# A change to a kernel

A Trainium2 kernel in raw Bass. Each change is traced through the code before it is run; then its result is given, and at the end why.

## The inputs

From the reference program:

~~~python
D_MODEL = 1024
BATCH = 1
SEQ = 512
DEPTH = 1
CHUNK = 64
GROUP_W = 512
N_GROUPS = 3
D_MIX = N_GROUPS * GROUP_W
H_A = 4
DH_A = GROUP_W // H_A
CONV_K = 4
POOL_WINDOWS = (2, 4, 8, 16)
N_POOL = len(POOL_WINDOWS)
DC_B = GROUP_W // N_POOL
H_C = 4
DH_C = GROUP_W // H_C
N_MEM = 256
EPS = 1e-6
_SIZES = (2 * GROUP_W, GROUP_W, GROUP_W, GROUP_W, 2 * H_A, GROUP_W, GROUP_W, GROUP_W, GROUP_W)
N_IN = sum(_SIZES)
_OFFS = tuple(int(v) for v in np.cumsum(_SIZES)[:-1])
SG_CHUNK = 128
SG_WIDTH = D_MODEL
SG_GROUPS = 8
SG_GROUP_DIM = SG_WIDTH // SG_GROUPS
GLA_HEADS = 4
GLA_KEY_DIM = D_MODEL // 2
GLA_VAL_DIM = D_MODEL
GLA_HEAD_K = GLA_KEY_DIM // GLA_HEADS
GLA_HEAD_V = GLA_VAL_DIM // GLA_HEADS
GLA_GATE_RANK = 16
GLA_GATE_TEMP = 16.0
GLA_CHUNK = 64
D_FF = 4 * D_MODEL
LN_EPS = 1e-5
DEEPNORM_ALPHA = (2.0 * DEPTH) ** 0.25
DEEPNORM_BETA = (8.0 * DEPTH) ** -0.25
D_IN = sum(SPLITS)
SPLIT_POINTS = [int(s) for s in np.cumsum(SPLITS)[:-1]]
def setup_inputs(seed=0):
    out = dict(first_inputs(seed))
    for name, value in second_inputs(seed + 1).items():
        if name != "x":
            out[name + "_2"] = value
    return out
def setup_inputs(seed=0):
    import zlib
    import numpy as np
    out = dict(_drawn_inputs(seed))
    spreads = {}
    factors = {'conv_b': 8.0,
     'mem_norm_g': 8.0,
     'b_in_2': 6.169,
     'sg_ln_g_2': 53.465,
     'sg_ln_b_2': 200.0,
     'sg_b_s_2': 6.223,
     'gla_w_gate2_2': 3.219,
     'gla_b_gate_2': 7.963,
     'gla_norm_g_2': 6.806,
     'ln1_b_2': 2.818,
     'ln2_b_2': 2.738,
     'pool_scale': 2.736,
     'mlstm_norm_g': 2.744}
    for name, (base, spread) in spreads.items():
        noise = np.random.default_rng([zlib.crc32(name.encode()), seed]).standard_normal(out[name].shape)
        drawn = base * np.exp(spread * noise) if base else spread * noise
        out[name] = __import__('jax').numpy.asarray(drawn.astype(out[name].dtype))
    for name, factor in factors.items():
        out[name] = (out[name] * factor).astype(out[name].dtype)
    return out
~~~

## The kernel

This version passes the check below. Parts that the changes do not touch are left out, as marked.

~~~python
import numpy as np
P = 128
S = 512
D = 1024
TT = S // P
KC = D // P
NMEM = 256
MT = NMEM // P
H = 4
GW = 512
RMS_EPS = 1e-6
LN_EPS = 1e-5
# ... lines 13 to 15 left out
LEVELS = 7
# ... lines 17 to 61 left out
def two_blocks(nc, a, out, x1_spill):
# ... lines 63 to 87 left out
    RAW = [place(f"w_raw{i}", [P, 2048]) for i in range(2)]
    WH = [place(f"w_hi{i}", [P, 2048], f32r) for i in range(2)]
    WL = [place(f"w_lo{i}", [P, 2048], f32r) for i in range(2)]
    XS = top[0]
    top[0] += 32 * K1
    TH = place("act_t_hi", [P, KC, S], f32r)
    TL = place("act_t_lo", [P, KC, S], f32r)
# ... lines 95 to 102 left out
    THIN_RAW = place("thin_w_raw", [P, KC, THIN])
    THIN_W = [place(f"thin_w_hi_lo{i}", [P, KC, 2 * THIN], f32r) for i in range(2)]
    PINV = place("pool_edge", [P, 4, 16])
    NHALF = place("minus_half", [P, 16])
    SSQ = place("mean_squares", [P, 16])
# ... lines 108 to 126 left out
    WH.append(at("w_hi2", [P, 2048], A + 40 * K1, f32r))
    WL.append(at("w_lo2", [P, 2048], A + 48 * K1, f32r))
    MEMH = at("mem_t_hi", [P, KC, NMEM], XS, f32r)
    MEML = at("mem_t_lo", [P, KC, NMEM], XS + 8 * K1, f32r)
    MEM = at("mem", [P, MT, D], XS + 16 * K1)
# ... lines 132 to 154 left out
    KM = at("k_mem", [P, H, NMEM], A + 72 * K1 + 64)
    VM = at("v_mem", [P, MT, GW], A + 76 * K1 + 64)
# ... lines 157 to 159 left out
    PROB = [at(f"probs{i}", [P, H, NMEM], A + 56 * K1 + 4 * K1 * i) for i in range(2)]
# ... lines 161 to 164 left out
    U = at("u_gelu", [P, KC, S], A)
# ... lines 166 to 171 left out
    R = at("r_silu", [P, KC, S], A + 56 * K1)
# ... lines 173 to 183 left out
    L2G = at("ln2_g_all", [P, D], A + 80 * K1)
    L2B = at("ln2_b_all", [P, D], A + 84 * K1)
    F1 = at("ff_hidden", [P, 8, 2048], A + 16 * K1)
    C_NORM, C_MEMN, C_CW, C_CB, C_MN, C_PS = 0, 8, 16, 48, 56, 60
    C_B2, C_B2G, C_GN, C_LOW, C_BG = 64, 64 + 40, 64 + 56, P, P + 1
    def col(c):
        return VC[:, c:c + 1]
    ctx = ExitStack()
    with ctx:
        bank = [ctx.enter_context(nc.psum_tensor(f"bank{b}", [P, 512], f32)) for b in range(8)]
        def sem(name):
# ... lines 195 to 200 stand in the diff
        ident_in, columns_in, tables_in, masks_in, thin_in, fg_in, wg2_in = (
            sem(s + "_in") for s in ("ident", "columns", "tables", "masks", "thin", "fg", "wg2"))
        thin_hi, thin_lo = sem("thin_hi"), sem("thin_lo")
        mem_in = [sem(f"mem_in{j}") for j in range(MT)]
        x_in = [sem(f"x_in{j}") for j in range(TT)]
        poolw_in, bv_in, ws_in, sg_in, bs_in, ln1_in, ln2_in = (sem(s + "_in") for s in
                                                                ("poolw", "bv", "ws", "sg", "bs", "ln1", "ln2"))
        x1_spilled, x1_back, stored = sem("x1_spilled"), sem("x1_back"), sem("stored")
        ones_set, alt_set, zeros_set, masks_set = (sem(s) for s in ("ones_set", "alt_set", "zeros_set", "masks_set"))
        squared, rstd_done = sem("squares_summed"), sem("rstd_done")
        mem_normed, x_normed, t_hi = (sem(s) for s in ("mem_normed", "x_normed", "turned_hi"))
        softplus_done, logf_done, g_done, m_done, floor_done = (sem(s) for s in
                                                                ("softplus_done", "logf_done", "g_done", "m_done", "floor_done"))
        conv_first, qk_done = sem("conv_first_tap"), sem("qk_done")
        ml_arg, ml_exp, ml_ss, ml_h = sem("mlstm_arg"), sem("mlstm_exp"), sem("mlstm_ss"), sem("mlstm_h_done")
        max_done, probs_done = sem("softmax_max"), sem("probs_normed")
        pooled, yb_done, x1_done = sem("pooled"), sem("yb_done"), sem("x1_done")
        lg_min, lg_softplus = sem("logit_min"), sem("logit_softplus")
        lv_arg, lv_exp, lv_qk = sem("level_arg"), sem("level_exp"), sem("level_operands")
        av_gelu, vhat_done, vh_ready, ga_sig, gb_sig = (sem(s) for s in
                                                        ("av_gelu", "vhat_done", "vh_ready", "ga_sigmoid", "gb_sigmoid"))
        qc_exp, qcum_done, kd_arg, kd_exp, kd_done, etot_done = (sem("gla_" + s) for s in
                                                                ("qcum_exp", "qcum", "kdec_arg", "kdec_exp", "kdec", "exp_total"))
        m_ready = sem("m_ready")
        centered = sem("ln_centered")
        ln_var, h1_done, h2_done, f1_done = sem("ln_var"), sem("h1_done"), sem("h2_done"), sem("f1_done")
        pool_chain, dve_chain, act_chain = sem("pool_chain"), sem("dve_chain"), sem("act_chain")
# ... lines 228 to 235 left out
        def drained(eng, key):
            b, u = turn[key]
            eng.wait_ge(bank_free[b], u + 1)
# ... lines 239 to 247 left out
        ff1_0, ff2_0 = first["ff1"], first["ff2"]
        WO, WO2 = first["w_out"], first["w_out2"]
        WO_GROUPS = (0, 2, 1)
        GATES = first["q"]
        TURN_X = {2: (0, 1, 2, 3), 3: (4, 5, 6, 7)}
        ML = first["z_a"]
        AT = ML + 4
        LOW = WO + 7
        LG = LOW + 1
        LV = first["v2"]
        GO = LV + 2 * LEVELS + 4
# ... lines 259 to 265 stand in the diff
            return ("fm", steps[name][c // 2], c % 2)
        @block.tensor
        def _(pe):
            n_used = [0]
            def take(b, key):
                turn[key] = (b, uses[b])
                if uses[b]:
                    pe.wait_ge(bank_free[b], uses[b])
                uses[b] += 1
                return bank[b]
            def give(ins, key):
                ins.then_inc(bank_full[turn[key][0]], 1)
            def three(dst, lh, ll, rh, rl, start, stop):
                pe.matmul(dst, lh, rh, start=start, stop=False)
                pe.matmul(dst, lh, rl, start=False, stop=False)
# ... lines 281 to 287 stand in the diff
                    for k in range(KC):
                        if chunk_ready and t == 0:
                            chunk_ready(k)
                        last = three(dst, wh[:, k, tile_of(t)], wlo[:, k, tile_of(t)], xh[:, k, :], xl[:, k, :],
                                     k == 0, k == KC - 1)
                    give(last, key)
                    if between and t == 0:
                        between()
                b, u = turn[key]
                block_done[n] = (bank_full[b], u + 1)
            def fm_block_by_halves(n, name, done, turns):
                wh, wlo = weights(n, (WH, WL))
                pe.wait_ge(w_lo, n + 1)
                for half in range(2):
                    c = slice(half * S // 2, (half + 1) * S // 2)
                    for t in range(2):
                        key = ("fm", n, t)
                        if half == 0:
                            take(t, key)
                        for k in range(KC):
                            if t == 0 and k % 4 == 0:
                                for j in (2 * half, 2 * half + 1):
                                    drained(pe, (name, j, k // 4))
                            last = three(bank[t][:, c], wh[:, k, tile_of(t)], wlo[:, k, tile_of(t)], TH[:, k, c], TL[:, k, c],
                                         k == 0, k == KC - 1)
                            if half == 0 and (t, k) in turns:
                                turn_row(name, done, turns[t, k])
                        if half:
                            give(last, key)
                b, u = turn[key]
                block_done[n] = (bank_full[b], u + 1)
            def tm_block(n, g, groups, lhs, tiles=TT, between=None):
                wh, wlo = weights(n, (WH, WL))
                pe.wait_ge(w_lo, n + 1)
# ... lines 322 to 330 left out
                        give(last, key)
                    if between and j == 1:
                        between()
                if g == groups - 1:
                    b, u = turn[key]
                    block_done[n] = (bank_full[b], u + 1)
                else:
                    n_used[0] += 1
                    last.then_inc(w_used, 1)
                    block_done[n] = (w_used, n_used[0])
            def tm_pair(n, groups, e, own, turn_one):
# ... lines 342 to 348 stand in the diff
                        pe.wait_ge(x_lo, e + b + 1)
                    if g == 0:
                        take(2 + j, key)
                    for kk in range(4):
                        xh, xl = x[b](kk)
                        last = three(bank[2 + j][:, :], xh[:, tile_of(j)], xl[:, tile_of(j)], w[b][0][:, kk, :], w[b][1][:, kk, :],
                                     g == 0 and kk == 0, b == 1 and kk == 3)
                    if b:
                        give(last, key)
                    elif j == TT - 1:
# ... lines 359 to 366 stand in the diff
                h, l = quarters(XH[slot][:, :]), quarters(XL[slot][:, :])
                return lambda kk: (h[:, kk, :], l[:, kk, :])
            def resident(h, l, g):
                return lambda kk: (h[:, 4 * g + kk, :], l[:, 4 * g + kk, :])
            def turn_four(src, b, key):
                dst = take(b, key)
                for i in range(4):
                    last = pe.transpose(dst[:, tile_of(i)], src(i), IDENT[:, :])
                give(last, key)
            def turn_mem():
                pe.wait_ge(ident_in, 16)
                pe.wait_ge(mem_normed, MT)
                for c in range(KC):
                    b, key = 4 + c // 2, ("memT", c // 2)
                    if c % 2 == 0:
                        take(b, key)
                    for j in range(MT):
                        q = (c % 2) * NMEM + j * P
# ... lines 385 to 391 left out
            def thin(i, key, chunk_ready=None):
                pe.wait_ge(thin_lo, i + 1)
                dst = take(7, key)[0:2 * THIN, :]
                for k in range(KC):
# ... lines 396 to 398 left out
                    last = pe.matmul(dst, THIN_W[i][:, k, :], TL[:, k, :], start=False, stop=k == KC - 1)
# ... lines 400 to 461 left out
            def mem_scores(j):
                if j == 0:
                    for c in range(H):
                        drained(pe, fm_key("qc", c))
                        drained(pe, fm_key("km", c))
                for i in range(2):
                    dst = take(2 + i, ("cs", j, i))
                    for h in (2 * i, 2 * i + 1):
                        q = (h % 2) * NMEM
                        last = pe.matmul(dst[:, q:q + NMEM], QC[:, h, tile_of(j)], KM[:, h, :], start=True, stop=True)
                    give(last, ("cs", j, i))
# ... lines 473 to 476 left out
            def mem_values(j):
# ... lines 478 to 481 left out
                for h in range(H):
                    for m in range(MT):
                        last = pe.matmul(dst[:, tile_of(h)], VM[:, m, tile_of(h)], PT[j % 2][:, 2 * h + m, :],
                                         start=m == 0, stop=m == MT - 1)
# ... lines 486 to 580 left out
                    turn_four(lambda c: RES[:, j, tile_of(4 * i + c)], 6 + i, (name, j, i))
            def side(n):
                turn_x(TURN_X.get(n, ()))
                if n == GATES: thin(0, "thin_gates", lambda k: drained(pe, ("xT", k)))
                if n == LOW: thin(1, "thin_low")
                if n == GATES + 1: gates()
                if n == GATES + 5: sum_f()
                if n == GATES + 6: g_rows()
                if n == GATES + 7: m_all(0, 6); m_columns()
                if n == GATES + 8: m_all(1, 6); m_all(2, 7); m_all(3, 5)
                if 0 <= n - ML < H: mlstm_scores(n - ML)
# ... lines 592 to 599 stand in the diff
                if n == LV + 4: ws_turn()
                if 0 <= n - LV < 2 * (LEVELS + 1): gla_pairs((n - LV) // 2 - 1, (n - LV) % 2)
                if 0 <= n - SG < 4: sg_mix(n - SG)
# ... lines 603 to 608 stand in the diff
                if n not in MID:
                    side(n)
                if n + 1 in PAIRED:
                    pass
                elif n == WO + 5:
                    tm_pair(n, 3, 4, 2, lambda j: turn_row("x1T", x1_done, j))
# ... lines 615 to 623 stand in the diff
                    g = len(WO_GROUPS) if name == "w_out" else 2
                    pe.wait_ge(x_lo, i + 1 + (0 if name == "w_out" else E_WO2))
                    tm_block(n, i % g, g, staged(i % 2))
                elif blocks[n][0] == "tm":
                    tm_block(n, i % 2, 2, resident(TH, TL, i % 2), between=(lambda: side(n)) if n in MID else None)
                else:
                    fm_block(n, TH, TL, between=(lambda: side(n)) if n in MID else None)
            fm_block_by_halves(ff1_0, "h1T", h1_done, {(0, 7): 2, (1, 7): 3})
            fm_block(ff1_0 + 1, TH, TL)
            u0 = list(uses)
            with pe.Fori(0, 7) as i:
                for b in range(2):
                    n = ff1_0 + 2 + b
                    wh, wlo = weights(n, (WH, WL))
                    pe.wait_ge(w_lo, i * 2 + (n + 1))
                    for t in range(2):
                        pe.wait_ge(bank_free[t], i * 2 + (u0[t] + b))
                        for k in range(KC):
                            last = three(bank[t][:, :], wh[:, k, tile_of(t)], wlo[:, k, tile_of(t)], TH[:, k, :], TL[:, k, :],
                                         k == 0, k == KC - 1)
# ... lines 644 to 650 left out
            for half in range(2):
                n0, e0, used0 = ff2_0 + 8 * half, E_FF2 + 8 * half, n_used[0]
                def group(g, more=0):
                    wh, wlo = weights(n0 + g, (WH, WL))
                    lhs = staged(g % 2)
                    pe.wait_ge(w_lo, more + (n0 + g + 1))
# ... lines 657 to 686 left out
        def _(act):
# ... lines 688 to 692 left out
            def split(n, loads=0, more=0):
                w = blocks[n][2].shape[1] * blocks[n][2].shape[2]
                act.wait_ge(w_loaded[n % 2], loads + 16 * (n // 2 + 1))
                if n >= 2 and slot_of(n) != 2:
                    s, v = block_done[n - 2]
                    act.wait_ge(s, more + v)
                act.activation(WH[slot_of(n)][:, 0:w], RAW[n % 2][:, 0:w], ACT.Copy).then_inc(w_hi, 1)
            def split_x(slot, src):
                act.activation(XH[slot][:, :], src, ACT.Copy).then_inc(x_hi, 1)
# ... lines 702 to 704 left out
            def mean_squares(dst, src, c, before=0):
                if before:
                    act.wait_ge(squared, before)
                act.activation(dst, src, ACT.Square, scale=1 / 32, accum_out=SSQ[:, c:c + 1]).then_inc(squared, 1)
            def gates_softplus():
                drained(act, "gates")
                link(act.activation(GT1[:, :, :], G8[:, :, H:2 * H], ACT.Abs))
                link(act.activation(GT1[:, :, :], GT1[:, :, :], ACT.Exp, scale=-1.0))
                act.activation(GT1[:, :, :], GT1[:, :, :], ACT.Ln, bias=1.0).then_inc(softplus_done, 1)
            def copy_m(h):
                b = full(act, ("m_all", h))
                free(act.activation(MB[:, h, :], b[:, :], ACT.Copy), ("m_all", h))
            def den_floor():
                drained(act, "m_columns")
                act.activation(FLOOR[:, :, :], FLOOR[:, :, :], ACT.Exp, scale=-1.0).then_inc(floor_done, 1)
# ... lines 720 to 722 left out
            def softmax_exp(j):
                act.wait_ge(max_done, j + 1)
                for h in range(H):
                    b = full(act, ("cs", j, h // 2))
                    ins = act.activation(PROB[j % 2][:, h, :], b[:, (h % 2) * NMEM:(h % 2 + 1) * NMEM], ACT.Exp,
                                         bias=SMX[:, h:h + 1], scale=SCALE, accum_out=SSUM[:, h:h + 1])
                    if h % 2:
                        free(ins, ("cs", j, h // 2))
            def probs_copy(j):
                for i in range(2):
                    b = full(act, ("pT", j, i))
                    free(act.activation(PT[j % 2][:, 4 * i:4 * i + 4, :], quarters(b[:, :]), ACT.Copy), ("pT", j, i))
            def logits_softplus():
                for f, kw in ((ACT.Abs, {}), (ACT.Exp, {"scale": -1.0}), (ACT.Ln, {"bias": 1.0})):
# ... lines 737 to 745 left out
            def copy_cum():
                for h in range(H):
                    b = full(act, ("cum", h))
                    free(act.activation(CUM[:, h * S:h * S + S], b[:, :], ACT.Copy), ("cum", h))
# ... lines 750 to 752 left out
            def squares_o(j):
                if j:
                    full(act, ("oT", j - 1, 1))
                for h in range(H):
                    b = full(act, ("o2", j, h // 2))
                    act.activation(OJ[:, h * DV:h * DV + DV], b[:, (h % 2) * DV:(h % 2 + 1) * DV], ACT.Square,
                                   scale=1 / 16, accum_out=SSQ[:, 10 + h:11 + h]).then_inc(squared, 1)
            def rows_hi(name, j):
                for i in range(2):
                    b = full(act, (name, j, i))
                    act.activation(TH[:, 4 * i:4 * i + 4, tile_of(j)], quarters(b[:, :]), ACT.Copy).then_inc(t_hi, 1)
            def side(n):
                if n == 0:
                    for j in range(TT):
                        act.wait_ge(x_in[j], 16)
                        mean_squares(XN[:, j, :], RES[:, j, :], MT + j)
                if n in (2, first["u"]):
                    i = 0 if n == 2 else 1
                    act.wait_ge(thin_in, 16 * (i + 1))
                    act.activation(THIN_W[i][:, :, 0:THIN], THIN_RAW[:, :, :], ACT.Copy).then_inc(thin_hi, 1)
                for c in TURN_X.get(n, ()):
                    b = full(act, ("xT", c))
                    act.activation(TH[:, c, :], b[:, :], ACT.Copy, scale=col(C_NORM + c)).then_inc(t_hi, 1)
                if n == GATES + 4: gates_softplus()
                if n == GATES + 7: copy_m(0)
                if n == GATES + 8: copy_m(1); copy_m(2); copy_m(3); den_floor()
                if 0 <= n - ML < H: mlstm_exp(n - ML)
                if 0 <= n - AT - 1 < TT: probs_copy(n - AT - 1)
                if 0 <= n - AT < TT: softmax_exp(n - AT)
# ... lines 782 to 784 left out
                if n == GO - 3:
# ... lines 786 to 788 left out
                if n == GO - 2:
                    act.wait_ge(kd_arg, 1)
                    act.activation(EE[:, :], EE[:, :], ACT.Exp).then_inc(kd_exp, 1)
                if n == GO - 1:
                    act.wait_ge(kd_done, 1)
                    for h in range(H):
                        b = full(act, ("kdT", h))
                        free(act.activation(KDT[:, h, :, :], quarters(b[:, :]), ACT.Copy), ("kdT", h))
                if 0 <= n - GO < TT: squares_o(n - GO)
            def drain(n):
                name, i = name_of(n)
                fm = [(("fm", n, t), 2 * i + t) for t in range(2)]
                if name == "km":
                    for key, c in fm:
                        b = full(act, key)
                        free(act.activation(KM[:, c, :], b[:, 0:NMEM], ACT.Copy), key)
                if name in ("vm", "v", "o") and i == 1:
                    dst, f = {"vm": (VM, ACT.Copy), "v": (V, ACT.Copy), "o": (O, ACT.Sigmoid)}[name]
                    for j in range(MT if name == "vm" else TT):
# ... lines 808 to 810 left out
                if name in ("q", "k"):
                    c0 = 4 if name == "k" else 0
                    for key, c in fm:
                        b = full(act, key)
                        act.activation(QK[:, c0 + c, :], b[:, :], ACT.Identity, bias=col(C_CB + c0 + c),
                                       scale=col(C_CW + 24 + c0 + c)).then_inc(conv_first, 1)
                    for key, c in fm:
                        drained(act, key)
                        act.activation(QK[:, c0 + c, :], QK[:, c0 + c, :], ACT.Silu).then_inc(qk_done, 1)
                to = {"qc": lambda c: QC[:, c, :], "u": lambda c: UP[:, c, PAD:PAD + S], "z_a": lambda c: Y[:, c, :],
                      "z_b": lambda c: Y[:, 4 + c, :], "z_c": lambda c: Y[:, 8 + c, :]}.get(name)
                if to:
                    for key, c in fm:
                        b = full(act, key)
                        free(act.activation(to(c), b[:, :], ACT.Silu if name[0] == "z" else ACT.Copy), key)
                if name == "w_out" and i == 5:
                    def squares(j):
                        drained(act, ("tm", n - 2, j))
                        mean_squares(SINK[:, :], RES[:, j, :], 6 + j, MT + TT + j)
# ... lines 830 to 837 stand in the diff
                if name == "a_v" and i % 2:
                    h = slice(i // 2 * 512, i // 2 * 512 + 512)
                    for j in range(TT):
                        drained(act, ("tm", n - 1, j))
                        act.activation(VH[:, j, h], VH[:, j, h], ACT.Gelu_apprx_tanh).then_inc(av_gelu, 1)
                if name in ("a_u", "g_a", "r", "g_b"):
                    for key, c in fm:
                        b = full(act, key)
                        if name == "a_u":
                            free(act.activation(U[:, c, :], b[:, :], ACT.Gelu_apprx_tanh, bias=col(C_B2 + c)), key)
                        if name == "g_a":
# ... lines 849 to 868 left out
                    act.wait_ge(m_ready, 4 if i == 0 else 8)
                    g, src = i % 2, R
                else:
                    return
                slot = OWN.get(n + 1, i % 2)
                if i >= 2 and slot < 2:
                    act.wait_ge(*block_done[n - 1])
                split_x(slot, src[:, 4 * g:4 * g + 4, :].rearrange("p a b -> p (a b)"))
            load_constants()
            act.wait_ge(ones_set, 1)
            act.activation(SSUM[:, 0:1], ONES[:, 0:1], ACT.Square)
# ... lines 880 to 886 stand in the diff
                q = (c % 2) * NMEM
                act.activation(MEMH[:, c, :], bank[4 + c // 2][:, q:q + NMEM], ACT.Copy, scale=col(C_MEMN + c)).then_inc(t_hi, 1)
            for n in range(ff1_0):
                split(n + 1)
                side(n)
                if n + 1 not in PAIRED:
                    stage(n)
                if n + 2 in PAIRED:
                    stage(n + 1)
                drain(n)
            def relus(m, group, more=0):
# ... lines 898 to 901 left out
            split(ff1_0 + 1)
            relus(0, 0)
            with act.Fori(0, 7) as i:
                split(ff1_0 + 2, i * 16, i * 2)
                relus(1, i, i * 2)
                split(ff1_0 + 3, i * 16, i * 2)
                relus(2, i + 1, i * 2)
            split(ff2_0)
# ... lines 910 to 914 left out
            for half in range(2):
                n0 = ff2_0 + 8 * half
                for g in (1, 2):
                    split(n0 + g)
# ... lines 919 to 921 left out
                with act.Fori(0, 2) as i:
                    for g in (3, 4):
                        split(n0 + g, i * 16, i * 2)
                        split_x(g % 2, F1[:, i * 2 + g, :])
                if half == 0:
                    split(n0 + 7)
                    split_x(1, F1[:, 7, :])
                    split(n0 + 8)
                    split_x(0, F1[:, 0, :])
                else:
                    act.wait_ge(x_lo, E_FF2 + 10)
                    split_x(3, F1[:, 7, :])
                    split(n0 + 7)
        @block.vector
        def _(dve):
# ... lines 937 to 941 left out
            def lower(dst, src, hi):
                return dve.tensor_tensor(dst, src, hi.bitcast(f32), ALU.subtract)
            def split(n, more=0):
                w = blocks[n][2].shape[1] * blocks[n][2].shape[2]
                dve.wait_ge(w_hi, more + (n + 1))
                lower(WL[slot_of(n)][:, 0:w], RAW[n % 2][:, 0:w], WH[slot_of(n)][:, 0:w]).then_inc(w_lo, 1)
            def split_x(slot, e, src, more=0):
                dve.wait_ge(x_hi, more + (e + 1))
                lower(XL[slot][:, :], src, XH[slot][:, :]).then_inc(x_lo, 1)
            def gates_logf():
# ... lines 952 to 957 left out
                dve.tensor_tensor(LF[:, :, :], LF[:, :, :], GT1[:, :, :], ALU.subtract).then_inc(logf_done, 1)
            def gates_g():
# ... lines 960 to 962 left out
                dve.tensor_tensor(GG[:, :, :], G8[:, :, 0:H], FS[:, :, :], ALU.subtract).then_inc(g_done, 1)
# ... lines 964 to 1001 left out
            def mlstm_out(h):
# ... lines 1003 to 1024 left out
                dve.wait_ge(rstd_done, MT + TT + h + 1)
# ... lines 1026 to 1031 left out
            def softmax(j):
# ... lines 1033 to 1041 left out
                dve.tensor_tensor(PROB[j % 2][:, :, :], PROB[j % 2][:, :, :],
                                  SSUM[:, :].unsqueeze(2).to_broadcast([P, H, NMEM]), ALU.mult).then_inc(probs_done, 1)
# ... lines 1044 to 1050 left out
            def pool_window(g):
# ... lines 1052 to 1061 left out
                link(dve.tensor_tensor(UP[:, g, edge], src[:, edge], UP[:, g, edge], ALU.subtract))
                dve.scalar_tensor_tensor(UP[:, g, rest], src[:, rest], 1 / w, UP[:, g, rest], ALU.mult,
                                         ALU.subtract).then_inc(pooled, 1)
# ... lines 1065 to 1077 left out
            def logits_rest():
                for j in range(TT):
                    dve.wait_ge(lg_softplus, j + 1)
                    free(dve.tensor_tensor(LF2[:, j, :], LF2[:, j, :], bank[turn["lg", j][0]][:, :], ALU.subtract), ("lg", j))
# ... lines 1082 to 1084 left out
            def level_args(l):
# ... lines 1086 to 1093 left out
                dve.tensor_tensor(ee[:, :, right], cum[:, :, right], mid, ALU.subtract).then_inc(lv_arg, 1)
                dve.tensor_tensor(ee[:, :, left], mid, cum[:, :, left], ALU.subtract).then_inc(lv_arg, 1)
# ... lines 1096 to 1122 left out
            def k_dec():
                dve.wait_ge(qcum_done, 1)
                cum = CUM[:, :].rearrange("p (c t) -> p c t", t=P)
                dve.tensor_tensor(EE[:, :].rearrange("p (c t) -> p c t", t=P), cum[:, :, P - 1:P].to_broadcast([P, H * TT, P]),
                                  cum, ALU.subtract).then_inc(kd_arg, 1)
                dve.wait_ge(kd_exp, 1)
                dve.tensor_tensor(KE[:, :], K2[:, :], EE[:, :], ALU.mult).then_inc(kd_done, 1)
            def gla_norm(j):
                dve.wait_ge(rstd_done, MT + TT + H + TT + TT + j + 1)
# ... lines 1132 to 1149 left out
            def gla_y(j, i):
                b = full(dve, ("oT", j, i))
                if GO + 1 + j > first["g_b"]:
                    drained(dve, ("fm", GO + j, 1))
# ... lines 1154 to 1170 left out
            def layer_scale(dst, j, r):
                dve.wait_ge(rstd_done, r)
                return dve.tensor_scalar(dst[:, j, :], dst[:, j, :], MV[:, j, 0:1], RST[:, j:j + 1], ALU.subtract, ALU.mult)
            def v_norm(j):
# ... lines 1175 to 1178 left out
                layer_scale(VH, j, MT + TT + H + TT + j + 1).then_inc(vhat_done, 1)
# ... lines 1180 to 1195 left out
            def side(n):
                if n == 0:
                    for j in range(TT):
                        dve.wait_ge(rstd_done, MT + j + 1)
                        dve.tensor_scalar(XN[:, j, :], RES[:, j, :], RST[:, MT + j:MT + j + 1], None, ALU.mult).then_inc(x_normed, 1)
                if n in (2, first["u"]):
                    i = 0 if n == 2 else 1
                    dve.wait_ge(thin_hi, i + 1)
                    lower(THIN_W[i][:, :, THIN:2 * THIN], THIN_RAW[:, :, :], THIN_W[i][:, :, 0:THIN]).then_inc(thin_lo, 1)
                for c in TURN_X.get(n, ()):
                    dve.wait_ge(t_hi, KC + c + 1)
                    free(dve.scalar_tensor_tensor(TL[:, c, :], bank[4 + c % 4][:, :], col(C_NORM + c),
                                                  TH[:, c, :].bitcast(f32), ALU.mult, ALU.subtract), ("xT", c))
                if n in (GATES, LOW):
                    key, dst, c = ("thin_gates", GATES_T, C_BG) if n == GATES else ("thin_low", ALT, C_LOW)
# ... lines 1211 to 1214 left out
                if n == GATES + 4:
# ... lines 1216 to 1219 left out
                if n == GATES + 5: gates_g()
                if n == GATES + 6: running_max()
                if n == GATES + 7: m_sum()
# ... lines 1223 to 1225 left out
                if n == AT:
# ... lines 1227 to 1229 left out
                if 0 <= n - AT - 2 < TT: mem_y(n - AT - 2)
                if 0 <= n - AT < TT: softmax(n - AT)
# ... lines 1232 to 1243 left out
                if n == GO - 3: q_cum()
                if n == GO - 2: k_dec()
                if 0 <= n - GO < TT: gla_norm(n - GO)
                if 0 <= n - GO - 1 < TT:
                    gla_y(n - GO - 1, 0)
                    if n > GO + 1:
                        gla_y(n - GO - 1, 1)
                if n == WO2 - 1: add_branches(4, 6)
            def add_half(n0, half, scale, j):
# ... lines 1253 to 1255 left out
                free(dve.scalar_tensor_tensor(r, r, scale, b[:, :], ALU.mult, ALU.add), key)
                drained(dve, key)
            def rows_lo(name, j, t0):
                for i in range(2):
                    dve.wait_ge(t_hi, t0 + 2 * j + i + 1)
                    free(lower(TL[:, 4 * i:4 * i + 4, tile_of(j)], quarters(bank[6 + i][:, :]),
                               TH[:, 4 * i:4 * i + 4, tile_of(j)]), (name, j, i))
            def center_rows(n0, j, g, v):
# ... lines 1264 to 1267 left out
                dve.scalar_tensor_tensor(RES[:, j, :], RES[:, j, :], MV[:, j, 0:1], g[:, :], ALU.subtract,
# ... lines 1269 to 1275 left out
            def drain(n):
# ... lines 1277 to 1284 left out
                    for j in range(TT):
                        add_half(n - 2, 0, 1.0, j)
                if name == "w_out" and i == 5:
                    dve.wait_ge(fg_in, 16)
                    def scale(j):
                        dve.wait_ge(rstd_done, MT + TT + H + j + 1)
                        r = RES[:, j, :]
                        dve.scalar_tensor_tensor(r, r, RST[:, 6 + j:7 + j], FG[:, :], ALU.mult, ALU.mult).then_inc(x1_done, 1)
                    for j in range(2):
                        add_half(n - 2, 1, 1.0, j)
                        scale(j)
# ... lines 1296 to 1305 stand in the diff
                        b = full(dve, key)
                        if name == "q2":
                            ins = dve.tensor_scalar(Q2[:, c * S:c * S + S], b[:, :], col(C_B2 + 16 + c), SCALE, ALU.add, ALU.mult)
                        else:
                            ins = dve.tensor_scalar(K2[:, c * S:c * S + S], b[:, :], col(C_B2 + 20 + c), None, ALU.add)
                        free(ins, key)
                if name in ("v2", "a_v") and i % 2:
                    dst, bias = (V2, BV) if name == "v2" else (VH, BAV)
                    h = slice(i // 2 * 512, i // 2 * 512 + 512)
                    dve.wait_ge(bv_in, 32)
                    for j in range(TT):
# ... lines 1317 to 1325 left out
                if n == GO + 1:
                    gla_y(0, 1)
                if name == "g_b":
                    for half in range(2):
                        drained(dve, ("oT", min(n - GO - 1, TT - 1), half))
# ... lines 1331 to 1343 left out
                if name == "w_out2" and i == 3:
                    dve.wait_ge(ln1_in, 32)
                    r0, t0 = MT + TT + H + 3 * TT, 2 * KC + 2 * TT
# ... lines 1347 to 1349 left out
                    rows_lo("h1T", 0, t0)
                    center_rows(n - 1, 2, L1G, TT)
                    rows_lo("h1T", 1, t0)
# ... lines 1353 to 1355 left out
                    rows_lo("h1T", 2, t0)
                    rows_lo("h1T", 3, t0)
            def stage(n):
                if n + 1 >= ff1_0:
                    return
                name, i = name_of(n + 1)
                slot = OWN.get(n + 1, i % 2)
                if name == "w_out":
                    g = WO_GROUPS[i % 3]
                    split_x(slot, i, Y[:, 4 * g:4 * g + 4, :].rearrange("p a b -> p (a b)"))
                if name == "w_out2":
                    g = i % 2
                    split_x(slot, E_WO2 + i, R[:, 4 * g:4 * g + 4, :].rearrange("p a b -> p (a b)"))
            dve.wait_ge(columns_in, 16)
# ... lines 1370 to 1376 stand in the diff
                ins = dve.scalar_tensor_tensor(MEML[:, c, :], bank[4 + c // 2][:, q:q + NMEM], col(C_MEMN + c),
                                               MEMH[:, c, :].bitcast(f32), ALU.mult, ALU.subtract)
                if c % 2:
                    free(ins, ("memT", c // 2))
            for n in range(ff1_0):
                split(n + 1)
                side(n)
                if n + 1 not in PAIRED:
                    stage(n)
                if n + 2 in PAIRED:
                    stage(n + 1)
                drain(n)
            def squares(m, group, more=0):
                for t in range(2):
                    dve.wait_ge(bank_free[t], more + (f0[t] + m + 1))
                    q = (2 * m + t) % 4 * S
                    f = F1[:, group, q:q + S]
                    dve.tensor_tensor(f, f, f, ALU.mult).then_inc(f1_done, 1)
            split(ff1_0 + 1)
            squares(0, 0)
            with dve.Fori(0, 7) as i:
                split(ff1_0 + 2, i * 2)
                squares(1, i, i * 2)
                split(ff1_0 + 3, i * 2)
                squares(2, i + 1, i * 2)
            split(ff2_0)
            split_x(0, E_FF2, F1[:, 0, :])
            squares(15, 7)
            for half in range(2):
                n0, e0 = ff2_0 + 8 * half, E_FF2 + 8 * half
                for g in (1, 2):
                    split(n0 + g)
                    split_x(g % 2, e0 + g, F1[:, g, :])
                with dve.Fori(0, 2) as i:
                    for g in (3, 4):
                        split(n0 + g, i * 2)
                        split_x(g % 2, e0 + g, F1[:, i * 2 + g, :], i * 2)
                if half == 1:
                    split_x(3, e0 + 7, F1[:, 7, :])
                    split(n0 + 7)
                else:
                    split(n0 + 7)
                    split_x(1, e0 + 7, F1[:, 7, :])
                    split(n0 + 8)
# ... lines 1421 to 1425 left out
            for j in range(TT):
                center_rows(ff2_0 + 8, j, L2G, 2 * TT)
                scale_rows(j, MT + TT + H + 4 * TT, L2B, TT, h2_done, 2 if j == TT - 1 else 1)
        @block.gpsimd
        def _(pool):
# ... lines 1431 to 1433 left out
                ins.then_inc(pool_chain, 1)
                pool.wait_ge(pool_chain, links[0])
            def rstd(dst, src, w, mean, eps):
                if roots[0]:
                    pool.wait_ge(rstd_done, roots[0])
                roots[0] += 1
                link(pool.tensor_scalar(RTMP[:, 0:w], src, mean, eps, ALU.mult, ALU.add))
                pool.tensor_tensor(dst, RTMP[:, 0:w], NHALF[:, 0:w], ALU.pow).then_inc(rstd_done, 1)
            def load_all(dst, src, s):
                pool.dma_start(dst, src.partition_broadcast(P)).then_inc(s, 16)
            pool.memset(ONES[:, :], 1.0).then_inc(ones_set, 1)
# ... lines 1445 to 1450 stand in the diff
            pool.memset(ALT[:, :], 1.0).then_inc(alt_set, 1)
            for h in range(H):
                pool.wait_ge(ml_ss, h + 1)
                rstd(RST[:, 10:14], SSQ[:, 10:14], 4, 1 / P, RMS_EPS)
            pool.wait_ge(ml_h, H)
            pool.dma_start(POOLW[:, :, :], a["pool_w"][0].rearrange("g c d -> c g d")).then_inc(poolw_in, 16)
            full(pool, ("yc", TT - 1))
            load_all(BV[:, :], a["b_in_2"][0, 3 * D:4 * D], bv_in)
            load_all(BAV[:, :], a["b_in_2"][0, D:2 * D], bv_in)
            for j in range(TT):
                pool.wait_ge(squared, MT + TT + j + 1)
                rstd(RST[:, 6 + j:7 + j], SSQ[:, 6 + j:7 + j], 1, 1.0, RMS_EPS)
            pool.wait_ge(x1_done, TT)
# ... lines 1464 to 1467 left out
            for i in range(2):
                drained(pool, ("x1T", TT - 1, i))
# ... lines 1470 to 1488 left out
            for j in range(TT):
                pool.wait_ge(squared, MT + 2 * TT + H * (j + 1))
                rstd(RST[:, 10:14], SSQ[:, 10:14], 4, 1.0, LN_EPS)
            pool.wait_ge(m_ready, KC)
# ... lines 1493 to 1499 left out
                rstd(RST[:, j % TT:j % TT + 1], MV[:, j % TT, 1:2], 1, 1.0, LN_EPS)
        @block.sync
        def _(sp):
            def load(n, src, more=0):
                if n >= 2:
                    sp.wait_ge(w_lo, more + (n - 1))
                k, c = blocks[n][2].shape[1:]
                sp.dma_start(RAW[n % 2][:, 0:k * c].rearrange("p (k c) -> p k c", c=c), src).then_inc(w_loaded[n % 2], 16)
            for j in range(MT):
                sp.dma_start(MEM[:, j, :], a["mem"][0, j * P:j * P + P, :]).then_inc(mem_in[j], 16)
            load(0, blocks[0][2])
# ... lines 1511 to 1516 stand in the diff
                sp.dma_start(THIN_RAW[:, :, :], w[0].rearrange("(k p) n -> p k n", p=P)[:, :, c:c + THIN]).then_inc(thin_in, 16)
            thin_load(a["w_in"], 5 * GW)
            sp.dma_start(TRIU[:, :], a["c_triu"]).then_inc(tables_in, 16)
            sp.dma_start(TRI16[:, :], a["c_triu16"]).then_inc(tables_in, 16)
            sp.dma_start(NSEL[:, :, :], a["c_nsel"]).then_inc(tables_in, 16)
            sp.dma_start(PINV[:, :, :], a["c_pool_edge"].partition_broadcast(P)).then_inc(tables_in, 16)
            sp.dma_start(MASKF[:, :, :], a["c_masks"]).then_inc(masks_in, 16)
            sp.dma_start(FG[:, :], a["final_norm_g"].partition_broadcast(P)).then_inc(fg_in, 16)
            for i in range(2):
                sp.dma_start(WG2[THIN * i:THIN * (i + 1), :], a["gla_w_gate2_2"][0]).then_inc(wg2_in, 16)
            sp.dma_start(WG2[2 * THIN:2 * THIN + 1, :], a["gla_b_gate_2"]).then_inc(wg2_in, 16)
            for n in range(4, ff1_0):
                load(n, blocks[n][2])
                if n == GATES + 5:
                    sp.wait_ge(thin_lo, 1)
                    thin_load(a["w_in_2"], 5 * D)
            up = a["w_ff1_2"][0].rearrange("(k p) (b c) -> b p k c", p=P, c=256)
            with sp.Fori(0, 8) as i:
# ... lines 1535 to 1537 left out
            for half in range(2):
                with sp.Fori(0, 4) as i:
                    for b in range(2):
                        load(ff2_0 + 8 * half + b, down[half, i * 2 + b], i * 2)
            for j in range(TT - 1):
                sp.wait_ge(h2_done, j + 1)
                sp.dma_start(out[0, j * P:j * P + P, :], RES[:, j, :]).then_inc(stored, 16)
            for i in range(2):
                sp.wait_ge(h2_done, TT + i)
                h = slice(i * D // 2, (i + 1) * D // 2)
                sp.dma_start(out[0, S - P:S, h], RES[:, TT - 1, h]).then_inc(stored, 16)
            sp.wait_ge(stored, 16 * (TT + 1))
# ... lines 1550 to 1585 left out
~~~

## The check

Each version is built for the chip and then run in the instruction-level simulator with its race detector on. The run must end, and the outputs must be finite and agree with the reference within bounds. A version can fail by a data race, a semaphore race, a deadlock, NaN or inf, wrong values, a read of memory that it has not written, or a refusal by the build. The simulator fills memory that was never written with NaN and refuses most reads of bytes that still belong to an earlier tile.

## Change 1, to the kernel above

~~~diff
--- before.py
+++ after.py
@@ -195,6 +195,7 @@
             return ctx.enter_context(nc.semaphore(name))
         w_loaded = [sem(f"w_loaded{i}") for i in range(2)]
         w_hi, w_lo, w_used = sem("w_hi_done"), sem("w_lo_done"), sem("w_block_used")
+        w0_hi, w0_lo = sem("w_first_second_half_hi"), sem("w_first_second_half_lo")
         x_hi, x_lo = sem("x_hi_done"), sem("x_lo_done")
         bank_full = [sem(f"bank_full{b}") for b in range(8)]
         bank_free = [sem(f"bank_free{b}") for b in range(8)]
@@ -259,7 +260,7 @@
         SG = first["a_u"] + 4
         OWN = {WO + 5: 2, WO2 + 3: 3}
         PAIRED = tuple(OWN)
-        MID = (GATES + 5, AT + 1, GO - 1, GO + 2)
+        MID = (GATES + 5, GO - 1, GO + 2)
         E_WO2 = 6
         E_FF2 = E_WO2 + 4
         def fm_key(name, c):
@@ -281,7 +282,8 @@
                 return pe.matmul(dst, ll, rh, start=False, stop=stop)
             def fm_block(n, xh, xl, tokens=S, chunk_ready=None, between=None):
                 wh, wlo = weights(n, (WH, WL))
-                pe.wait_ge(w_lo, n + 1)
+                if n:
+                    pe.wait_ge(w_lo, n + 1)
                 for t in range(wh.shape[2] // P):
                     key = ("fm", n, t)
                     dst = take(t, key)[:, 0:tokens]
@@ -342,7 +344,7 @@
                 w = [weights(n - 1 + b, (WH, WL)) for b in range(2)]
                 x = [staged(0), staged(own)]
                 n0 = n + 1 - groups
-                for b, j in ((0, 0), (0, 1), (1, 0), (0, 2), (1, 1), (0, 3), (1, 2), (1, 3)):
+                for b, j in ((0, 0), (0, 1), (1, 0), (1, 1), (0, 2), (1, 2), (0, 3), (1, 3)):
                     g, key = groups - 2 + b, ("tm", n0, j)
                     if j == 0:
                         pe.wait_ge(w_lo, n + b)
@@ -359,8 +361,8 @@
                         n_used[0] += 1
                         last.then_inc(w_used, 1)
                         block_done[n - 1] = (w_used, n_used[0])
-                    if (b, j) in ((0, 3), (1, 2)) and turn_one:
-                        turn_one(j - 3 if b == 0 else 1)
+                    if j == 2 and turn_one:
+                        turn_one(b)
                 b, u = turn["tm", n0, TT - 1]
                 block_done[n] = (bank_full[b], u + 1)
             def staged(slot):
@@ -592,8 +594,8 @@
                 if 0 <= n - ML - 1 < H: mlstm_sums(n - ML - 1)
                 if 0 <= n - ML - 2 < H: mlstm_turn(n - ML - 2)
                 if 0 <= n - AT - 2 < TT: mem_values(n - AT - 2)
+                if 0 <= n - AT < TT: mem_scores(n - AT)
                 if 0 <= n - AT - 1 < TT: probs_turn(n - AT - 1)
-                if 0 <= n - AT < TT: mem_scores(n - AT)
                 if n == WO - 1: pool_mix()
                 if n == LG: gate_logits()
                 if n == LV: cum_sums()
@@ -603,6 +605,12 @@
                 if n == GO - 1: kdec_turn()
                 if 0 <= n - GO - 1 < TT: gla_turn(n - GO - 1)
                 if 0 <= n - GO < TT: gla_out(n - GO)
+            def mem_chunk(k):
+                if k == 0:
+                    pe.wait_ge(w_lo, 1)
+                if k == KC // 2:
+                    pe.wait_ge(w0_lo, 1)
+                drained(pe, ("memT", k // 2))
             turn_mem()
             for n in range(ff1_0):
                 name, i = name_of(n)
@@ -615,9 +623,9 @@
                 elif n == WO2 + 3:
                     tm_pair(n, 2, E_WO2 + 2, 3, lambda j: turn_row("h1T", h1_done, j))
                 elif n == WO + 6:
-                    fm_block_by_halves(n, "x1T", x1_done, {(0, 7): 2, (1, 2): 3})
+                    fm_block_by_halves(n, "x1T", x1_done, {(0, 0): 2, (1, 3): 3})
                 elif name == "km":
-                    fm_block(n, MEMH, MEML, NMEM, (lambda k: drained(pe, ("memT", k // 2))) if i == 0 else None)
+                    fm_block(n, MEMH, MEML, NMEM, mem_chunk if n == 0 else None)
                 elif name == "vm":
                     tm_block(n, i, 2, resident(MEMH, MEML, i), MT)
                 elif name in ("w_out", "w_out2"):
@@ -830,8 +838,8 @@
                     squares(0)
                     squares(1)
                     rows_hi("x1T", 0)
+                    squares(2)
                     rows_hi("x1T", 1)
-                    squares(2)
                     squares(3)
                     rows_hi("x1T", 2)
                     rows_hi("x1T", 3)
@@ -880,7 +888,9 @@
             for j in range(MT):
                 act.wait_ge(mem_in[j], 16)
                 mean_squares(SINK[:, :], MEM[:, j, :], j, j)
-            split(0)
+            act.wait_ge(w_loaded[0], 16)
+            act.activation(WH[0][:, 0:1024], RAW[0][:, 0:1024], ACT.Copy).then_inc(w_hi, 1)
+            act.activation(WH[0][:, 1024:], RAW[0][:, 1024:], ACT.Copy).then_inc(w0_hi, 1)
             act.wait_ge(columns_in, 16)
             for c in range(KC):
                 full(act, ("memT", c // 2))
@@ -1296,10 +1306,10 @@
                     rows_lo("x1T", 0, 2 * KC)
                     add_half(n - 2, 1, 1.0, 2)
                     rows_lo("x1T", 1, 2 * KC)
+                    scale(2)
                     add_half(n - 2, 1, 1.0, 3)
-                    scale(2)
+                    rows_lo("x1T", 2, 2 * KC)
                     scale(3)
-                    rows_lo("x1T", 2, 2 * KC)
                     rows_lo("x1T", 3, 2 * KC)
                 if name in ("q2", "k2"):
                     for key, c in fm:
@@ -1370,7 +1380,8 @@
             for j in range(MT):
                 dve.wait_ge(rstd_done, j + 1)
                 dve.tensor_scalar(MEM[:, j, :], MEM[:, j, :], RST[:, j:j + 1], None, ALU.mult).then_inc(mem_normed, 1)
-            split(0)
+            dve.wait_ge(w_hi, 1)
+            lower(WL[0][:, 0:1024], RAW[0][:, 0:1024], WH[0][:, 0:1024]).then_inc(w_lo, 1)
             for c in range(KC):
                 dve.wait_ge(t_hi, (c | 1) + 1)
                 q = (c % 2) * NMEM
@@ -1445,6 +1456,9 @@
             pool.memset(V[:, :, :, P:P + 1], 1.0).then_inc(ones_set, 1)
             link(pool.memset(NHALF[:, :], -0.5))
             for c in range(MT + TT):
+                if c == MT:
+                    pool.wait_ge(w0_hi, 1)
+                    pool.tensor_tensor(WL[0][:, 1024:], RAW[0][:, 1024:], WH[0][:, 1024:].bitcast(f32), ALU.subtract).then_inc(w0_lo, 1)
                 pool.wait_ge(squared, c + 1)
                 rstd(RST[:, c:c + 1], SSQ[:, c:c + 1], 1, 1.0, RMS_EPS)
             full(pool, ("m_all", H - 1))
@@ -1511,6 +1525,7 @@
             load(1, blocks[1][2])
             for j in range(TT):
                 sp.dma_start(RES[:, j, :], a["x"][0, j * P:j * P + P, :]).then_inc(x_in[j], 16)
+            sp.wait_ge(w0_lo, 1)
             load(2, blocks[2][2])
             load(3, blocks[3][2])
             def thin_load(w, c):
~~~

### Trace

1. Hunks, in order.
 - Two semaphores, `w0_hi` and `w0_lo`.
 - `MID` loses `AT + 1`, so PE runs `side(AT + 1)` before that block.
 - `fm_block` skips its `w_lo` wait when `n == 0`.
 - `tm_pair` visits rows as (0,0),(0,1),(1,0),(1,1),(0,2),(1,2),(0,3),(1,3) on banks 2 to 5. `turn_one(0)` now follows (0,2); `turn_one(1)` follows (1,2).
 - `mem_scores` (banks 2, 3) precedes `probs_turn`.
 - New `mem_chunk` holds the waits for block 0. `WO + 6` turns rows at (0,0) and (1,3).
 - ACT takes `squares(2)` before `rows_hi("x1T", 1)`.
 - ACT splits block 0 in two halves; DVE lowers columns 0:1024; Pool lowers 1024:2048.
 - DVE moves `scale(2)` before `add_half(..., 3)`, and `rows_lo("x1T", 2)` before `scale(3)`.
 - SP waits `w0_lo >= 1` before `load(2)`.

2. Halves of block 0. `RAW[0]` is [128, 2048] and is seen as 8 chunks of 256 columns. Columns 0:1024 are k = 0..3, and 1024: is k = 4..7. `mem_chunk(0)` waits `w_lo >= 1`, set by DVE after `w_hi >= 1`, so both first halves exist. `mem_chunk(4)` waits `w0_lo >= 1`, set by Pool after `w0_hi >= 1`, so both second halves exist. `chunk_ready` runs only for t = 0; t = 1 follows on the same queue. The hunk relies on block 0 being `km`. The block list is left out, but the `memT` waits were attached to `km` i = 0 and PE turns `mem` first, which fits.

3. Do the counts still match? `w_hi` gets one increment for block 0 and one for each later split, so DVE `split(1)` waiting for 2 meets ACT's `split(1)`. `w_lo` likewise gets one from DVE. `w0_hi` and `w0_lo` each have one increment and one producer. No wait can be met by a different increment. Closed.

4. Reuse of `RAW[0]`. `load(2)` waits `w_lo >= 1`, which covers DVE's read, and the new `sp.wait_ge(w0_lo, 1)` covers Pool's. ACT's two reads are behind `w_hi` and `w0_hi`, which those waits imply. Later use of `WL[0]`: ACT's next split into slot 0 waits for `block_done[0]`, the full of bank 1, and PE passed `w0_lo >= 1` before that. Pool's write is therefore ordered before DVE's next write.

5. Could the start-up loop cycle? Pool at c = 0, 1 waits `squared >= 1, 2`, made by ACT before its split. At c = 2 Pool waits `w0_hi`, made by ACT without waiting for Pool in between. DVE's `mem_normed` needs `rstd_done` 1 and 2, both before Pool's new wait. SP issued `mem`, block 0, block 1 and `x` before its own new wait. No cycle.

6. Is Pool's operation legal? All three operands are SBUF, 1024 four-byte elements, in the form that `lower` uses. The Trainium skill forbids GpSimd PSUM. The three views start at the same partition. Pool's neighbours touch `NHALF`, `RTMP` and `RST`, not `WL[0]`. Closed.

7. Memory attention. At AT + 1 PE now issues scores(1), then turns probs(0). Scores(1) needs banks 2, 3 freed by `softmax_exp(0)`, done in ACT's `side(AT)`. ACT then does `probs_copy(0)` before `softmax_exp(1)`. If `probs_turn` used bank 2 or 3 this would cycle; its `take` line is left out. `SSUM` is protected: ACT's exp(1) follows `probs_copy(0)`, whose full follows `probs_done` for row 0. `PROB[j % 2]` alternates. Nothing printed in `side(AT + 1)` needs the result of block AT + 1, so its move ahead of the block adds no visible wait.

8. `tm_pair` arithmetic. Each bank 2 + j sees b = 0 before b = 1: (0,1) before (1,1), (0,2) before (1,2), (0,3) before (1,3). `start` stays on g == 0, kk == 0. For `w_out2`, (0,j) takes the bank before (1,j) uses it. The w and x waits are at j == 0, still first for each b.

9. Row turns at WO + 5. `turn_one(0)` after (0,2) needs `x1_done >= 1`: DVE `add_half` row 0 needs the full from (1,0), ACT `squares(0)` follows, Pool roots, DVE scales. (1,0) is already issued. `turn_one(1)` after (1,2) needs row 1, whose full came at (1,1), and banks 6, 7 freed by `rows_lo("x1T", 0)`. That needs `rows_hi` row 0, whose transposes are already issued.

10. Does an earlier wait block DVE from reaching `drain(WO + 5)`? In that iteration both ACT and DVE do `split(WO + 6)` first. ACT waits `block_done[WO + 4]` unless `slot_of(WO + 6) == 2`. That entry is `w_used` incremented at (0,3), which now lies after `turn_one(0)`. With a parity slot PE would wait for `x1_done`, DVE for `w_hi`, and ACT for (0,3): a cycle. With slot 2 ACT passes straight through. `slot_of` is left out. The third pair `w_hi2`/`w_lo2` and the exemption `slot_of(n) != 2` exist for some block; the one after a pair, when both parity slots are busy, is where they serve, and the early (1,0) would gain little otherwise. The same question holds for `ff1_0` after WO2 + 3. It remains open on the printed lines, leaning to safe.

11. ACT and DVE after that. ACT: squares 0, 1, hi(0), squares 2, hi(1), squares 3, hi(2), hi(3). DVE: add/scale 0, add/scale 1, lo(0), add 2, lo(1), scale 2, add 3, lo(2), scale 3, lo(3). `squares(2)` needs add 2, which needs (1,2), issued before `turn_one(1)`, and lo(0), which follows hi(0). lo(1) needs hi(1), which follows squares 2, already possible. scale 2 has its square. add 3 needs (1,3), issued after `turn_one(1)`, whose banks lo(0) freed. The `squared` and `t_hi` orders are unchanged, so every constant still names the same row.

12. Block WO + 6. After (t, k) = (0, 0), PE turns row 2: `x1_done >= 3` comes from scale 2, and banks 6, 7 from lo(1). Neither needs later PE work. DVE's lo(2), now before scale 3, needs hi(2), which needs squares 3 (add 3 is done) and this turn, which does not need scale 3. Row 3 at (1,3) needs scale 3 and lo(2). Half 1 waits for both rows. Closed.

13. The WO2 pair. `turn_one(0)` and `turn_one(1)` need rows 0 and 1, whose fulls (1,0) and (1,1) are issued. `center_rows` row 2 comes after `rows_lo("h1T", 0)` and needs (1,2), issued before `turn_one(1)`. The lines between are left out.

14. Weighing. The start-up split closes by `w0_hi`, `w0_lo` and SP's wait. The row reordering closes on every printed wait. The riskiest new access is Pool's write of `WL[0][:, 1024:]`, closed by `pe.wait_ge(w0_lo, 1)` at k = 4. The main remaining risk is a deadlock if `slot_of(WO + 6)` is a parity slot, with the hidden bank of `probs_turn` second. The third weight slot makes the first unlikely. The forecast is a pass.

Verdict before the run: it passes the check (chance of passing: 76 in 100).

### Result

The version passed the check.

## Why change 1 passed

A near version failed with a semaphore race:

~~~text
SemaphoreRace: DVE (I-5937) increments semaphore 103:w_lo_done from 1 to 2 and is not ordered after SP (I-7505)'s wait for it >= 1, which can be met by Pool (I-7306) (incremented it to 1) and also by this update: on hardware the wait may pass after either.
~~~

From that version to this one:

~~~diff
--- before.py
+++ after.py
@@ -196,5 +196,5 @@
         w_loaded = [sem(f"w_loaded{i}") for i in range(2)]
         w_hi, w_lo, w_used = sem("w_hi_done"), sem("w_lo_done"), sem("w_block_used")
-        w0_hi, w0_lo = sem("w_first_half_hi"), sem("w_first_half_lo")
+        w0_hi, w0_lo = sem("w_first_second_half_hi"), sem("w_first_second_half_lo")
         x_hi, x_lo = sem("x_hi_done"), sem("x_lo_done")
         bank_full = [sem(f"bank_full{b}") for b in range(8)]
@@ -608,7 +608,7 @@
             def mem_chunk(k):
                 if k == 0:
+                    pe.wait_ge(w_lo, 1)
+                if k == KC // 2:
                     pe.wait_ge(w0_lo, 1)
-                if k == KC // 2:
-                    pe.wait_ge(w_lo, 1)
                 drained(pe, ("memT", k // 2))
             turn_mem()
@@ -890,6 +890,6 @@
                 mean_squares(SINK[:, :], MEM[:, j, :], j, j)
             act.wait_ge(w_loaded[0], 16)
-            act.activation(WH[0][:, 0:1024], RAW[0][:, 0:1024], ACT.Copy).then_inc(w0_hi, 1)
-            act.activation(WH[0][:, 1024:], RAW[0][:, 1024:], ACT.Copy).then_inc(w_hi, 1)
+            act.activation(WH[0][:, 0:1024], RAW[0][:, 0:1024], ACT.Copy).then_inc(w_hi, 1)
+            act.activation(WH[0][:, 1024:], RAW[0][:, 1024:], ACT.Copy).then_inc(w0_hi, 1)
             act.wait_ge(columns_in, 16)
             for c in range(KC):
@@ -1381,6 +1381,6 @@
                 dve.wait_ge(rstd_done, j + 1)
                 dve.tensor_scalar(MEM[:, j, :], MEM[:, j, :], RST[:, j:j + 1], None, ALU.mult).then_inc(mem_normed, 1)
-            dve.wait_ge(w0_hi, 1)
-            lower(WL[0][:, 0:1024], RAW[0][:, 0:1024], WH[0][:, 0:1024]).then_inc(w0_lo, 1)
+            dve.wait_ge(w_hi, 1)
+            lower(WL[0][:, 0:1024], RAW[0][:, 0:1024], WH[0][:, 0:1024]).then_inc(w_lo, 1)
             for c in range(KC):
                 dve.wait_ge(t_hi, (c | 1) + 1)
@@ -1458,6 +1458,6 @@
             for c in range(MT + TT):
                 if c == MT:
-                    pool.wait_ge(w_hi, 1)
-                    pool.tensor_tensor(WL[0][:, 1024:], RAW[0][:, 1024:], WH[0][:, 1024:].bitcast(f32), ALU.subtract).then_inc(w_lo, 1)
+                    pool.wait_ge(w0_hi, 1)
+                    pool.tensor_tensor(WL[0][:, 1024:], RAW[0][:, 1024:], WH[0][:, 1024:].bitcast(f32), ALU.subtract).then_inc(w0_lo, 1)
                 pool.wait_ge(squared, c + 1)
                 rstd(RST[:, c:c + 1], SSQ[:, c:c + 1], 1, 1.0, RMS_EPS)
~~~

The place most easily broken is the split of block 0 between DVE and Pool, because `w_lo` is a running count. SP's `load` waits `w_lo` for `n - 1`, so `load(2)` waits for 1 before it overwrites `RAW[0]`.

Here every `w_lo` increment comes from DVE: `lower(WL[0][:, 0:1024], ...).then_inc(w_lo, 1)`, then `split(1)` behind it on the same strict FIFO queue. Pool's half has its own count, `w0_lo`, which SP also awaits by `sp.wait_ge(w0_lo, 1)`.

In the near version Pool's half incremented `w_lo` and DVE's half `w0_lo`. The message shows Pool (I-7306) taking `w_lo_done` to 1 and DVE (I-5937) taking it from 1 to 2, not ordered after SP (I-7505)'s wait for 1. The DVE increment is likely `split(1)`. It waits for `w_hi` only, so nothing puts it after Pool's subtraction. If DVE came first, SP could pass both waits and load over the second half of `RAW[0]` while Pool still reads it (not run).

The rule is the message's: a wait must not be met by either of two unordered increments. Swapping the names in the ACT, DVE, Pool and PE lines leaves `w_lo` with one engine.

On a chip. No chip run of this version is shown, and a pass in the simulator leaves that open.

The trace in hindsight. The forecast was right. Steps 3 and 4 decided it: one engine produces `w_lo`, `w0_lo` has a single increment, and `load(2)` is behind both. Step 3 closed the race in few words and did not say what a `w_lo` increment from Pool would do. Step 7 left the bank of `probs_turn` open, step 10 left `slot_of(WO + 6)` and `ff1_0` open on a likelihood, and steps 2 and 13 rested on left-out lines. The pass shows no deadlock from these in the simulator. Step 10's reading, a third slot after a pair, fits the result, though the line itself is not printed.

To carry over. When one block's work is divided between two engines, check that each increment of the running semaphore is ordered after every wait that does not count it, or after the increments which that wait counts. One way is to keep that semaphore on one engine and give the other half its own, awaited by each reader and by the load that reuses the buffer.
